# Transformer blocks with modulated norms, mixed attention and gated feed-forward layers

A Trainium2 kernel in raw Bass, and a series of changes to it. Each change is traced through the code, then its result is given.

The kernel keeps the activations in `x`, eight chunks of 128 features by 256 tokens, and walks a list of steps for norms, projections, attention and feed-forward layers. Weight pieces stream by DMA into the six slots of `raw`; ACT and DVE split each one that is not of kind "m" into the three slots of `whi` and `wlo`, and `triple` multiplies high and low parts on PE into PSUM. In `attention`, sixteen pairs of head and query block pass through `scores`, `weigh`, `turn` and `values`, with rows in `S`, their transposes in `PT`, and PSUM banks guarded by the list `free`. An instruction to be waited for raises its engine's semaphore, or for a DMA a separate one, through `done`, which returns a token of name and count, and `wait` makes an engine wait for that count. A token exists only once its instruction has been issued, so every wait points back to earlier code.

## The inputs

The reference program's inputs, by name, type and shape:

~~~text
x: float32 [1, 256, 1024]
c: float32 [1, 1024]
positions: int32 [1, 256]
mod_w: float32 [2, 1024, 9216]
mod_b: float32 [2, 9216]
norm_g: float32 [2, 3, 1024]
ffn_w_gate: float32 [2, 2, 1024, 2816]
ffn_w_up: float32 [2, 2, 1024, 2816]
ffn_w_down: float32 [2, 2, 2816, 1024]
fox_w_in: float32 [1, 1024, 3088]
fox_b_f: float32 [1, 16]
fox_q_g: float32 [1, 64]
fox_k_g: float32 [1, 64]
fox_w_out: float32 [1, 1024, 1024]
dil_w_in: float32 [1, 1024, 9216]
dil_q_g: float32 [1, 3, 64]
dil_k_g: float32 [1, 3, 64]
dil_w_out: float32 [1, 1024, 1024]
p_2: float32 [2, 1, 256, 256]
w_in_2: float32 [2, 1024, 6656]
na_rpb_2: float32 [2, 8, 15, 31]
ret_decay_f_2: float32 [2, 4]
ret_decay_b_2: float32 [2, 4]
w_branch_a_2: float32 [2, 512, 1024]
w_branch_b_2: float32 [2, 1024, 1024]
w_out_2: float32 [2, 1024, 1024]
ln1_g_2: float32 [2, 1024]
ln1_b_2: float32 [2, 1024]
w_up_2: float32 [2, 1024, 5632]
conv_w_2: float32 [2, 3, 5632]
conv_b_2: float32 [2, 5632]
w_down_2: float32 [2, 2816, 1024]
w_ple_gate_2: float32 [2, 1024, 1024]
w_ple_proj_2: float32 [2, 256, 1024]
ln2_g_2: float32 [2, 1024]
ln2_b_2: float32 [2, 1024]
~~~

## The kernel

This version passes the check below. Parts that the changes do not touch are left out, as marked.

~~~python
import math
from contextlib import ExitStack
import concourse.bass as bass
from concourse import mybir
F32 = mybir.dt.float32
F32R = mybir.dt.float32r
I32 = mybir.dt.int32
ALU = mybir.AluOpType
ACT = mybir.ActivationFunctionType
AX = mybir.AxisListType
P = 128
T = 256
D = 1024
NC = D // P
F = 2816
FB = F // P
RAW = 6
CONV = 3
PIECE = 2048
BIG = 1e30
ALPHA = 4.0 ** 0.25
class Sync:
# ... lines 23 to 28 left out
    def add(self, name):
        self.sem[name] = self.ctx.enter_context(self.nc.semaphore(name))
        self.count[name] = 0
    def done(self, ins, name, n=1):
        self.count[name] += n
        ins.then_inc(self.sem[name], n)
        return (name, self.count[name])
    def wait(self, eng, ename, *tokens):
        for tok in tokens:
            if tok is None:
                continue
            if isinstance(tok, list):
                self.wait(eng, ename, *tok)
                continue
            name, value = tok
            if self.seen.get((ename, name), 0) < value:
                eng.wait_ge(self.sem[name], value)
                self.seen[(ename, name)] = value
def build(nc, a, out):
    root = ExitStack()
    with root:
        sy = Sync(nc, root)
        for n in ("pe", "act", "dve", "pool", "ld", "st", "c", "a"):
            sy.add("s_" + n)
        for i in range(RAW):
            sy.add(f"s_raw{i}")
        class Eng:
            def __init__(self, eng, name):
                self.eng, self.name = eng, name
            def wait(self, *toks):
                sy.wait(self.eng, self.name, *toks)
            def done(self, ins):
                return sy.done(ins, "s_" + self.name)
        pe, act, dve, pool, sp = (Eng(nc.tensor, "pe"), Eng(nc.scalar, "act"), Eng(nc.vector, "dve"),
                                  Eng(nc.gpsimd, "pool"), Eng(nc.sync, "sp"))
        def last(e):
            return ("s_" + e.name, sy.count["s_" + e.name])
        def sb(name, shape, dt, ctx=root):
            return ctx.enter_context(nc.sbuf_tensor(name, shape, dt))
        raw = sb("raw", [P, RAW, PIECE], F32)
        whi = sb("whi", [P, CONV, PIECE], F32R)
        wlo = sb("wlo", [P, CONV, PIECE], F32R)
        x = sb("x", [P, NC, T], F32)
        xhi = sb("xhi", [P, NC, T], F32R)
        xlo = sb("xlo", [P, NC, T], F32R)
        ident = sb("ident", [P, P], F32)
        mean = sb("mean", [P, P], F32)
        ccol = sb("ccol", [P, NC], F32)
# ... lines 77 to 87 left out
        gs = sb("gs", [P, 3, NC], F32)
        epst = sb("epst", [P, 3], F32)
        sqb = sb("sqb", [P, 4, T], F32)
        st = sb("st", [P, 8], F32)
        ln = sb("ln", [P, 2, 4, NC], F32)
        ps = root.enter_context(nc.psum_tensor("ps", [P, 8, 512], F32))
        G0, G1, G2, G3, D0, D1, D2, D3 = range(8)
        free = [None] * 8
        def bank_wait(e, *banks):
            for b in banks:
                e.wait(free[b])
        def load(dst, src, *toks):
            pool.wait(*toks)
            return sy.done(nc.gpsimd.dma_start(dst, src), "s_ld", 16)
        def loads_done():
            return ("s_ld", sy.count["s_ld"])
        t_ccol = sy.done(nc.sync.dma_start(ccol[:, :], a["c"]), "s_c", 16)
        for dst, src in ((modb[:, :, :], a["mod_b"]), (ng[:, :, :], a["norm_g"]), (ident[:, :], a["k_ident"]),
                         (x[:, :, :], a["x"]), (inv[:, :, :], a["k_inv"]), (pos[:, :], a["positions"]),
                         (cw[:, :, :, :], a["conv"]), (rot[:, :, :, :], a["k_rot"]), (ln[:, :, :, :], a["ln"])):
            t_small = sy.done(nc.scalar.dma_start(dst, src), "s_a", 16)
        dve.done(nc.vector.memset(csil[:, :, :], 0.0))
# ... lines 110 to 112 left out
        pieces = []
        def plan(kind, srcs):
            pieces.append(dict(kind=kind, srcs=srcs))
        def kview(w, k0, k1, c0, c1):
            return w[k0 * P:k1 * P, c0:c1].rearrange("(k p) n -> p k n", p=P)
        def plan_unit(w, c0, c1=None, kind="w", nk=NC):
            for k0 in range(0, nk, 4):
                plan(kind, [((4, 512), 0, 512, kview(w, k0, k0 + 4, c0, c0 + 512))])
# ... lines 121 to 128 left out
        def plan_mod(i, u):
            plan_unit(a["mod_w"][i], 512 * u, kind="m")
# ... lines 131 to 143 left out
        steps = []
        def step(kind, **kw):
            steps.append(dict(kind=kind, **kw))
        def plan_first():
# ... lines 148 to 263 left out
        for s in steps:
            stream(s)
        state = dict(dma=0, conv=0, use=0, cslot=0)
        raw_free = [None] * RAW
        conv_free = [None] * CONV
        def emit_dma(p):
            slot = p % RAW
            sp.wait(raw_free[slot])
            n = 0
            for shape, c0, c1, src in pieces[p]["srcs"]:
                size = shape[0] * shape[1]
                v = raw[:, slot, 0:size].rearrange("p (k n) -> p k n", k=shape[0])[:, :, c0:c1]
                tok = sy.done(nc.sync.dma_start(v, src), f"s_raw{slot}", 16)
                n = size
            pieces[p]["landed"] = tok
            pieces[p]["n"] = n
            pieces[p]["slot"] = slot
        def emit_conv(p):
            pc = pieces[p]
            if pc["kind"] == "m":
                return
            slot, n = pc["slot"], pc["n"]
            c = state["cslot"] % CONV
            state["cslot"] += 1
            pc["c"] = c
            act.wait(pc["landed"], conv_free[c])
            t_hi = act.done(nc.scalar.activation(whi[:, c, 0:n], raw[:, slot, 0:n], ACT.Copy))
            dve.wait(t_hi, pc["landed"], conv_free[c])
            t_lo = dve.done(nc.vector.tensor_tensor(wlo[:, c, 0:n], raw[:, slot, 0:n],
                                                    whi[:, c, 0:n].bitcast(F32), ALU.subtract))
            raw_free[slot] = [t_hi, t_lo]
            pc["conv"] = [t_hi, t_lo]
        def ensure(ahead=CONV):
            use = state["use"]
            while state["conv"] < len(pieces):
                p = state["conv"]
                if p >= use + RAW or (pieces[p]["kind"] != "m" and
                                      sum(pieces[j]["kind"] != "m" for j in range(use, p)) >= ahead):
                    break
                if state["dma"] <= p:
                    emit_dma(state["dma"])
                    state["dma"] += 1
                    continue
                emit_conv(p)
                state["conv"] += 1
            while state["dma"] < len(pieces) and state["dma"] < use + RAW:
                emit_dma(state["dma"])
                state["dma"] += 1
        def next_piece(k, n, ahead=CONV):
            ensure(ahead)
            p = state["use"]
            pc = pieces[p]
            pe.wait(pc["conv"])
            c = pc["c"]
            vh = whi[:, c, 0:k * n].rearrange("p (k n) -> p k n", k=k)
            vl = wlo[:, c, 0:k * n].rearrange("p (k n) -> p k n", k=k)
            return vh, vl, pc
        def piece_used(pc, tok):
            if pc["kind"] == "m":
                raw_free[pc["slot"]] = tok
            else:
                conv_free[pc["c"]] = tok
            state["use"] += 1
        def raw_piece(k, n):
            ensure()
            pc = pieces[state["use"]]
            pe.wait(pc["landed"])
            return raw[:, pc["slot"], 0:k * n].rearrange("p (k n) -> p k n", k=k), pc
        deferred = []
        def run_deferred():
            while deferred:
                deferred.pop(0)()
        def mm(out_, l, r, start, stop):
            return nc.tensor.matmul(out_, l, r, start=start, stop=stop, skip_group_check=True)
        pair = [0]
        def next_pair():
            pair[0] ^= 1
            return (G2, G3) if pair[0] else (G0, G1)
        def triple(o, w, v, h, l, first, final):
            mm(o, w, h, first, False)
            mm(o, v, h, False, False)
            return mm(o, w, l, False, final)
        def feature_unit(ah, al, need, nk=NC, banks=None, tail=None):
            b0, b1 = banks or next_pair()
            pe.wait(free[b0], free[b1])
            for k0 in range(0, nk, 4):
                n = min(4, nk - k0)
                end = tail and k0 + 4 >= nk
                vh, vl, pc = next_piece(n, 512, 2 if end else CONV)
                def block(m, kk):
                    o = ps[:, b0 if m < 2 else b1, (m % 2) * T:(m % 2 + 1) * T]
                    return triple(o, vh[:, kk, m * P:(m + 1) * P], vl[:, kk, m * P:(m + 1) * P], ah[:, k0 + kk, :],
                                  al[:, k0 + kk, :], k0 + kk == 0 and m % 2 == 0, k0 + kk == nk - 1)
                if end:
                    for kk in range(n):
# ... lines 359 to 413 left out
        def mod_unit(i, u, bank):
            pe.wait(t_c, free[bank])
            for h in range(2):
                v, pc = raw_piece(4, 512)
                for kk in range(4):
                    ins = mm(ps[32 * kk:32 * kk + 32, bank, :], csil[:, 4 * h + kk, :], v[:, kk, :], h == 0, h == 1)
                tok = pe.done(ins)
                piece_used(pc, tok)
            run_deferred()
            act.wait(tok, mrow_free[0])
            t = act.done(nc.scalar.activation(mrow[:, :], ps[:, bank, :], ACT.Copy))
            free[bank] = t
            deferred.append(lambda: mod_turn(i, u, bank, t))
        def mod_turn(i, u, bank, t):
            pe.wait(t, free[bank], t_small)
            for m in range(4):
                ins = nc.tensor.transpose(ps[:, bank, m * P:(m + 1) * P], mrow[:, m * P:(m + 1) * P], ident[:, :])
            tok = pe.done(ins)
            mrow_free[0] = tok
            c0 = mod[:, 4 * u:4 * u + 4]
            dve.wait(tok, mod_tok.get(("used", u // 2)), t_small)
            t = dve.done(nc.vector.tensor_reduce(
                c0, ps[:, bank, :].rearrange("p (m g n) -> p m g n", m=4, g=4)[:, :, :, 0], AX.X, ALU.add))
            free[bank] = t
            dve.wait(t)
            t = dve.done(nc.vector.tensor_tensor(c0, c0, modb[:, i, 4 * u:4 * u + 4], ALU.add))
            s, kind = u // 6, (u % 6) // 2
            if u % 2:
                dve.wait(t)
                c0 = (3 * s + kind) * NC
                if kind == 1:
                    t = dve.done(nc.vector.scalar_tensor_tensor(
                        out=ascale[:, s, :], in0=mod[:, c0:c0 + NC], scalar=1.0, in1=ng[:, 3 * i + s, :],
                        op0=ALU.add, op1=ALU.mult))
                elif kind == 2:
                    t = dve.done(nc.vector.tensor_scalar(gs[:, s, :], mod[:, c0:c0 + NC], 1.0 if s == 1 else 0.5,
                                                         None, ALU.mult))
                mod_tok[(i, s, kind)] = t
        xt = [t_small] * NC
        xn_tok = [None] * NC
        def spread_columns(tok, bank):
            pe.wait(tok, free[bank], t_small)
            for t in range(2):
                ins = mm(ps[:, bank, t * P:(t + 1) * P], st[:, 2 + t:3 + t].to_broadcast([P, P]),
                         ident[:, :], t == 0, True)
            return pe.done(ins)
        def preload(func):
            act.wait(t_ones)
            act.done(nc.scalar.activation(st[:, 6:7], epst[:, 0:1], func))
        def square(m, tok):
            s = m % 4
            act.wait(tok, sq_free[s])
            return act.done(nc.scalar.activation(sqb[:, s, :], x[:, m, :], ACT.Square))
        def stat(m, tok, squares):
            pe.wait(tok, t_ones)
            if m == 0:
                pe.wait(free[G0])
            t = pe.done(mm(ps[:, G0, 0:T], mean[:, :], sqb[:, m % 4, :] if squares else x[:, m, :], m == 0,
                           m == NC - 1))
            if squares:
                sq_free[m % 4] = t
            return t
        def rstd_row(tok, eps, src=G0, dst=G1, between=None):
            dve.wait(tok, t_small)
            for t in range(2):
                td = dve.done(nc.vector.tensor_tensor_reduce(
                    junk[:, t, :], ps[:, src, t * P:(t + 1) * P], ident[:, :], 1.0, 0.0, ALU.mult, ALU.add,
                    st[:, 4 + t:5 + t]))
            free[src] = td
            act.wait(td, t_ones)
            ta = act.done(nc.scalar.activation(st[:, 0:2], st[:, 4:6], ACT.Sqrt, bias=epst[:, eps:eps + 1]))
            dve.wait(ta)
            tr = dve.done(nc.vector.reciprocal(st[:, 2:4], st[:, 0:2]))
            if between:
                between()
            return spread_columns(tr, dst)
        sq_free = [None] * 4
        junk = sb("junk", [P, 2, P], F32)
        nb_free = [None] * 4
        xread = [None]
        def split_chunk(m, src, tok):
            act.wait(tok, xread[0])
            th = act.done(nc.scalar.activation(xhi[:, m, :], src, ACT.Copy))
            dve.wait(th)
            tl = dve.done(nc.vector.tensor_tensor(xlo[:, m, :], src, xhi[:, m, :].bitcast(F32), ALU.subtract))
            xn_tok[m] = [th, tl]
            return tl
        class Tail:
            def __init__(self, update, mode, lag=2):
                self.update, self.mode, self.lag = update, mode, lag
# ... lines 504 to 515 left out
            def flush(self, left):
                while len(self.queue) > left:
                    for m, tok in self.queue.pop(0):
                        self.tok = stat(m, tok, self.mode == "square")
# ... lines 520 to 524 left out
        def norm(i, s, nbuf, tok, between=None):
# ... lines 526 to 535 left out
            for m in range(NC):
# ... lines 537 to 539 left out
                dve.wait(tb, nb_free[b], xt[m])
                t1 = dve.done(nc.vector.tensor_tensor(nbuf[:, b, :], x[:, m, :], ps[:, G1, 0:T], ALU.mult))
                act.wait(t1, am, bm, xread[0])
                sc, bi = ascale[:, s, m:m + 1], mod[:, c0 + m:c0 + m + 1]
                th = act.done(nc.scalar.activation(xhi[:, m, :], nbuf[:, b, :], ACT.Identity, scale=sc, bias=bi))
                tv = act.done(nc.scalar.activation(nbuf[:, b, :], nbuf[:, b, :], ACT.Identity, scale=sc, bias=bi))
                pend.append((m, b, th, tv))
                if len(pend) > 1:
                    low(*pend.pop(0))
            low(*pend.pop(0))
            free[G1] = t1
            mod_tok[("used", 3 * s)] = tv
            ensure()
        def need_x(kc):
            return xn_tok[kc]
# ... lines 555 to 573 left out
        def tag():
            tags[0] += 1
            return f"_{tags[0]}"
        def gateup(q):
# ... lines 578 to 582 left out
            free[b0] = ta
            dve.wait(ta, tok)
            td = dve.done(nc.vector.tensor_tensor(e2, e1, ps[:, b1, :], ALU.mult))
            free[b1] = td
            hidden_split(q, e2, td, s)
        def hidden_split(q, src, td, s):
            h = wk["hhi"][:, 2 * q:2 * q + 2, :].rearrange("p k n -> p (k n)")
            l = wk["hlo"][:, 2 * q:2 * q + 2, :].rearrange("p k n -> p (k n)")
            act.wait(td)
            th = act.done(nc.scalar.activation(h, src, ACT.Copy))
            dve.wait(th)
            tl = dve.done(nc.vector.tensor_tensor(l, src, h.bitcast(F32), ALU.subtract))
            wk["ef"][s] = tl
            wk["ht"][2 * q] = wk["ht"][2 * q + 1] = [th, tl]
        def down(q, tail=None):
            if q == 0:
                pe.wait(free[D0], free[D1], free[D2], free[D3])
            end = q == FB // 2 - 1
            vh, vl, pc = next_piece(2, 1024, 2 if end else CONV)
            hh, hl = wk["hhi"], wk["hlo"]
            def block(k, m):
                kk = k - 2 * q
                return triple(ps[:, D0 + m // 2, (m % 2) * T:(m % 2 + 1) * T], vh[:, kk, m * P:(m + 1) * P],
                              vl[:, kk, m * P:(m + 1) * P], hh[:, k, :], hl[:, k, :], k == 0 and m % 2 == 0,
                              k == FB - 1)
            if not end:
                for k in (2 * q, 2 * q + 1):
                    pe.wait(wk["ht"][k])
                    for m in range(NC):
                        ins = block(k, m)
                piece_used(pc, pe.done(ins))
                run_deferred()
                return
            pe.wait(wk["ht"][2 * q], wk["ht"][2 * q + 1])
            for b in range(4):
                for k in (2 * q, 2 * q + 1):
                    for m in (2 * b, 2 * b + 1):
                        ins = block(k, m)
                tok = pe.done(ins)
                wk["dt"][2 * b] = wk["dt"][2 * b + 1] = tok
                if b == 3:
                    piece_used(pc, tok)
                tail.step((2 * b, 2 * b + 1))
            tail.flush(0)
        def dblk(m):
            return ps[:, D0 + m // 2, (m % 2) * T:(m % 2 + 1) * T]
        def residual(i, s):
            def update(m):
                dve.wait(wk["dt"][m], mod_tok[(i, s, 2)], xt[m])
                xt[m] = dve.done(nc.vector.scalar_tensor_tensor(
                    out=x[:, m, :], in0=dblk(m), scalar=gs[:, s, m:m + 1], in1=x[:, m, :],
                    op0=ALU.mult, op1=ALU.add))
                free[D0 + m // 2] = xt[m]
            return update
        def out_unit(u, ah, al, need, tail=None):
            wk.setdefault("dt", [None] * NC)
            if u == 0:
                _, _, tok = feature_unit(ah, al, need, banks=(D0, D1))
                wk["dt"][0:4] = [tok] * 4
                return
            first = [True]
            def on_bank(b, tok):
                wk["dt"][4 + 2 * b] = wk["dt"][5 + 2 * b] = tok
                if first[0]:
                    first[0] = False
                    tail.step((0, 1))
                    tail.step((2, 3))
                tail.step((4 + 2 * b, 5 + 2 * b))
            feature_unit(ah, al, need, banks=(D2, D3), tail=on_bank)
            tail.flush(0)
        def attn_scratch(c, n):
            wk["S"] = sb("S" + tag(), [P, 3, n], F32, c)
            wk["PT"] = sb("PT" + tag(), [P, 4, n], F32, c)
            wk["nm"] = sb("nm" + tag(), [P, 16], F32, c)
            wk["rs"] = sb("rs" + tag(), [P, 16], F32, c)
            wk["ri"] = sb("ri" + tag(), [P, 16], F32, c)
            wk["afree"] = dict(s=[None] * 3, pt=[None] * 4)
        def attention(groups, klen, bias, emit, toks):
            seq = [(2 * c + w, qt) for c in range(4) for qt in range(2) for w in range(2)]
            rec = []
            S, PT, nm, rs, ri = wk["S"], wk["PT"], wk["nm"], wk["rs"], wk["ri"]
            pe.wait(toks)
            s_free, pt_free = wk["afree"]["s"], wk["afree"]["pt"]
            def scores(j):
                h, qt = seq[j]
                kl = klen(qt)
                b = D0 + 2 * (j % 2)
                pe.wait(free[b], free[b + 1])
                r, c = (h % 2) * 64, h // 2
                for g, (qT, kT, v) in enumerate(groups):
                    bk, off = b + (g * kl) // 512, (g * kl) % 512
                    ins = mm(ps[:, bk, off:off + kl], qT[r:r + 64, c, qt * P:(qt + 1) * P],
                             kT[r:r + 64, c, 0:kl], True, True)
                tok = pe.done(ins)
                n = kl * len(groups)
                s = j % 3
                sv = S[:, s, 0:n]
                pv = ps[:, b:b + 2, :].rearrange("p a n -> p (a n)")[:, 0:n]
                dve.wait(tok, s_free[s])
                td = dve.done(nc.vector.tensor_tensor_reduce(sv, pv, bias(h, qt), 1.0, 3e38, ALU.add, ALU.min,
                                                             nm[:, j:j + 1]))
                free[b] = free[b + 1] = td
                act.wait(td)
                ta = act.done(nc.scalar.activation(sv, sv, ACT.Exp, bias=nm[:, j:j + 1], scale=-1.0,
                                                   accum_out=rs[:, j:j + 1]))
                rec.append((sv, ta, n, kl))
            def weigh(j):
                sv, ta, n, kl = rec[j]
                dve.wait(ta)
                tr = dve.done(nc.vector.reciprocal(ri[:, j:j + 1], rs[:, j:j + 1]))
                dve.wait(tr)
                tn = dve.done(nc.vector.tensor_scalar(sv, sv, ri[:, j:j + 1], None, ALU.mult))
                rec[j] = (sv, tn, n, kl)
            def turn(j):
                sv, ta, n, kl = rec[j]
                bt = G0 if n > 512 else G0 + j % 2
                banks = (G0, G1) if n > 512 else (bt,)
                pe.wait(ta, t_small)
                bank_wait(pe, *banks)
                for b in range(n // P):
                    o = ps[:, bt + b // 4, (b % 4) * P:(b % 4 + 1) * P]
                    ins = nc.tensor.transpose(o, sv[:, b * P:(b + 1) * P], ident[:, :])
                tok = pe.done(ins)
                s_free[j % 3] = tok
                s = j % 4
                pv = ps[:, bt:bt + len(banks), :].rearrange("p a n -> p (a n)")[:, 0:n]
                act.wait(tok, pt_free[s])
                te = act.done(nc.scalar.activation(PT[:, s, 0:n], pv, ACT.Copy))
                for b in banks:
                    free[b] = te
                rec[j] = rec[j] + (te,)
            def values(j):
                h, qt = seq[j]
                c = h // 2
                bank = G2 + c % 2
                if qt == 0:
                    pe.wait(free[bank])
                pe.wait(rec[j - 1][4], rec[j][4])
                kl = rec[j][3]
                nb = kl // P
                tot = nb * len(groups)
                for b in range(tot):
                    g, kb = b // nb, b % nb
                    for w in range(2):
                        hd = 2 * c + w
                        ins = mm(ps[64 * w:64 * w + 64, bank, qt * P:(qt + 1) * P],
                                 groups[g][2][:, kb, hd * 64:(hd + 1) * 64],
                                 PT[:, (j - 1 + w) % 4, b * P:(b + 1) * P], b == 0, b == tot - 1)
                tok = pe.done(ins)
                pt_free[(j - 1) % 4] = pt_free[j % 4] = tok
                if qt == 1:
                    emit(c, bank, tok)
            n = len(seq)
            for j in range(n + 3):
                if j < n:
                    scores(j)
                if 0 <= j - 1 < n:
                    weigh(j - 1)
                if 0 <= j - 2 < n:
                    turn(j - 2)
                if j >= 4 and j % 2 == 0:
                    values(j - 3)
        def emit_split(hi, lo, res):
            def emit(c, bank, tok):
                act.wait(tok)
                th = act.done(nc.scalar.activation(hi[:, c, :], ps[:, bank, 0:T], ACT.Copy))
                dve.wait(th, tok)
                tl = dve.done(nc.vector.tensor_tensor(lo[:, c, :], ps[:, bank, 0:T], hi[:, c, :].bitcast(F32),
                                                      ALU.subtract))
                free[bank] = tl
                res[c] = [th, tl]
            return emit
        def emit_keep(dst, res):
            def emit(c, bank, tok):
                act.wait(tok)
                res[c] = act.done(nc.scalar.activation(dst[:, c, :], ps[:, bank, 0:T], ACT.Copy))
                free[bank] = res[c]
            return emit
        def mix_attention(hh, *args):
# ... lines 762 to 770 left out
            xn_tok[4:8] = res
        def turn_chunks(src, n, toks, banks, scale=None):
            pe.wait(toks, t_small)
            for b in banks:
                pe.wait(free[b])
            out_ = []
            for c in range(n):
                for t in range(2):
                    o = ps[:, banks[c // 2], (c % 2) * T + t * P:(c % 2) * T + (t + 1) * P]
                    ins = nc.tensor.transpose(o, src[:, t, c * P:(c + 1) * P], ident[:, :])
                out_.append(pe.done(ins))
            return out_
        def turn_split(src, n, toks, hi, lo, c0=0, banks=(G0, G1, G2, G3)):
            tk = turn_chunks(src, n, toks, banks[:n // 2])
            res = []
            for j in range(n // 2):
                b = banks[j]
                h = hi[:, c0 + 2 * j:c0 + 2 * j + 2, :].rearrange("p k n -> p (k n)")
                l = lo[:, c0 + 2 * j:c0 + 2 * j + 2, :].rearrange("p k n -> p (k n)")
# ... lines 790 to 796 left out
        def head_norm(b0, b1, tok, gain, dstT, turned=False):
            y = ps[:, b0:b0 + 2, :].rearrange("p t (h d) -> p (t h) d", d=64)
            tm, hs = wk["tm"], wk["hs"]
            act.wait(tok, wk["tmf"])
            ta = act.done(nc.scalar.activation(tm[:, :, :], ps[:, b0:b0 + 2, :], ACT.Square))
            dve.wait(ta)
            t1 = dve.done(nc.vector.tensor_reduce(hs[:, 0, :], tm[:, :, :].rearrange("p t (h d) -> p (t h) d", d=64),
                                                  AX.X, ALU.add))
# ... lines 805 to 873 left out
        def fox_f():
            b, _ = next_pair()
            pe.wait(free[b])
            vh, vl, pc = next_piece(NC, 16)
            for kc in range(NC):
                pe.wait(xn_tok[kc])
                ins = triple(ps[0:16, b, 0:T], vh[:, kc, :], vl[:, kc, :], xhi[:, kc, :], xlo[:, kc, :], kc == 0,
                             kc == NC - 1)
            tok = pe.done(ins)
            piece_used(pc, tok)
            fl = wk["fl"]
            z, t_, l_, o_ = fl[:, 0, :], fl[:, 1, :], fl[:, 2, :], fl[:, 3, :]
            act.wait(tok, wk["ldt"])
            t1 = act.done(nc.scalar.activation(z, ps[0:16, b, 0:T], ACT.Identity, bias=wk["bf"][:, 0:1]))
            free[b] = t1
            act.wait(t1)
            t2 = act.done(nc.scalar.activation(t_, z, ACT.Abs))
            act.wait(t2)
            t3 = act.done(nc.scalar.activation(t_, t_, ACT.Exp, scale=-1.0))
            act.wait(t3)
            t4 = act.done(nc.scalar.activation(l_, t_, ACT.Ln, bias=1.0))
            t0 = dve.done(nc.vector.memset(wk["cT"][:, :], 0.0))
            dve.wait(t4)
            t5 = dve.done(nc.vector.scalar_tensor_tensor(out=z, in0=z, scalar=0.0, in1=l_, op0=ALU.min,
                                                         op1=ALU.subtract))
            t6 = dve.done(nc.vector.memset(o_, 1.0))
            dve.wait(t5, t6, t0)
            wk["ct"] = dve.done(nc.vector.tensor_tensor_scan(wk["cT"][0:16, :], o_, z, 0.0, ALU.mult, ALU.add))
        def fox_bias(hh):
            pe.wait(wk["ct"], t_small)
            dve.wait(wk["ldt"], last(pe))
            for h in range(8):
                g = 8 * hh + h
# ... lines 907 to 958 left out
        def make_rope():
            tmp = ExitStack()
            rp = sb("rp", [P, 5, 2, 16], F32, tmp)
            posf = sb("posf", [P, 2], F32, tmp)
            V = nc.vector
            c1 = 6.28125
            c2 = 0.0019350051879882812
            c3 = 2 * math.pi - c1 - c2
            magic = 12582912.0
            ang = rp[:, 0, :, :]
            dve.wait(t_small)
            chain(lambda: V.tensor_copy(posf[:, :], pos[:, :]))
            for t in range(2):
                chain(lambda: V.tensor_scalar(rp[:, 0, t, :], inv[:, 0, :], posf[:, t:t + 1], None, ALU.mult))
            for w, (off, q, r) in enumerate(((0.25, 1, 2), (0.0, 3, 4))):
                n, d = rp[:, q, :, :], rp[:, r, :, :]
                chain(lambda: V.tensor_scalar(n, ang, 1.0 / (2 * math.pi), off, ALU.mult, ALU.add),
                      lambda: V.tensor_scalar(n, n, magic, None, ALU.add),
                      lambda: V.tensor_scalar(n, n, -magic, None, ALU.add),
                      lambda: V.scalar_tensor_tensor(out=d, in0=n, scalar=-c1, in1=ang, op0=ALU.mult, op1=ALU.add),
                      lambda: V.scalar_tensor_tensor(out=d, in0=n, scalar=-c2, in1=d, op0=ALU.mult, op1=ALU.add),
                      lambda: V.scalar_tensor_tensor(out=d, in0=n, scalar=-c3, in1=d, op0=ALU.mult, op1=ALU.add),
                      lambda: V.tensor_scalar(d, d, math.pi / 2 if w == 0 else 0.0, None, ALU.add),
                      lambda: V.tensor_scalar(d, d, 3.1415925, -3.1415925, ALU.min, ALU.max))
            act.wait(last(dve))
            act.done(nc.scalar.activation(rope[:, 0, :, :], rp[:, 2, :, :], ACT.Sin))
            t = act.done(nc.scalar.activation(rp[:, 0, :, :], rp[:, 4, :, :], ACT.Sin))
            dve.wait(t)
            wk["rt"] = dve.done(V.tensor_tensor(rope[:, 1, :, :], rp[:, 0, :, :], inv[:, 1, :].unsqueeze(1)
                                                .to_broadcast([P, 2, 16]), ALU.mult))
            tmp.close()
# ... lines 990 to 1005 left out
        def layer_norm(i, j, nxt, tok):
            preload(ACT.Sqrt)
            for m in range(NC):
                dve.wait(tok, xt[m])
                xt[m] = dve.done(nc.vector.tensor_tensor(x[:, m, :], x[:, m, :], ps[:, G0, 0:T], ALU.subtract))
                pe.wait(square(m, xt[m]))
                if m == 0:
                    pe.wait(free[G1])
                tk = pe.done(mm(ps[:, G1, 0:T], mean[:, :], sqb[:, m % 4, :], m == 0, m == NC - 1))
                sq_free[m % 4] = tk
            free[G0] = xt[-1]
            tb = rstd_row(tk, 1, G1, G0)
            pend = []
            def low(m, th):
                dve.wait(th, xt[m])
                xn_tok[m] = [th, dve.done(nc.vector.tensor_tensor(xlo[:, m, :], x[:, m, :],
                                                                  xhi[:, m, :].bitcast(F32), ALU.subtract))]
            for m in range(NC):
                if m == 4:
                    ensure(2)
                dve.wait(tb, xt[m])
                t1 = dve.done(nc.vector.tensor_tensor(x[:, m, :], x[:, m, :], ps[:, G0, 0:T], ALU.mult))
                act.wait(t1, t_small)
                g, b = ln[:, i, 2 * j, m:m + 1], ln[:, i, 2 * j + 1, m:m + 1]
                if nxt:
                    act.wait(xread[0])
                    th = act.done(nc.scalar.activation(xhi[:, m, :], x[:, m, :], ACT.Identity, scale=g, bias=b))
                xt[m] = act.done(nc.scalar.activation(x[:, m, :], x[:, m, :], ACT.Identity, scale=g, bias=b))
                if nxt:
                    pend.append((m, th))
                    if len(pend) > 1:
                        low(*pend.pop(0))
            if nxt:
                low(*pend.pop(0))
            free[G0] = t1
            ensure()
        def na_begin(i):
            c = enter()
            wk["ctx"] = c
            wk["yahi"] = sb("yahi" + tag(), [P, 4, T], F32R, c)
            wk["yalo"] = sb("yalo" + tag(), [P, 4, T], F32R, c)
            wk["sg"] = sb("sg" + tag(), [P, 2, 2, 1024], F32, c)
            wk["sgt"] = [[None, None], [None, None]]
            n = ExitStack()
            wk["nctx"] = n
            wk["at"] = []
            wk["qT"] = sb("nqT" + tag(), [P, 4, T], F32, n)
            wk["kT"] = sb("nkT" + tag(), [P, 4, T], F32, n)
            wk["v"] = sb("nv" + tag(), [P, 2, 512], F32, n)
            wk["bias"] = sb("nbias" + tag(), [P, 8, 2, T], F32, n)
            attn_scratch(n, T)
            load(wk["bias"][:, :, :, :], a["na_rpb_2"][i])
            pool.wait(loads_done())
            wk["at"].append(pool.done(nc.gpsimd.tensor_scalar(wk["bias"][:, :, :, :], wk["bias"][:, :, :, :], -1.0,
                                                              None, ALU.mult)))
# ... lines 1061 to 1126 left out
        def ret_in(u):
            b0, b1, tok = token_unit(need_x)
            if u < 2:
# ... lines 1130 to 1148 left out
                dst = (wk["qT"], wk["kT"])[u]
                def turn():
                    tk = turn_chunks(wk["tm"], 4, t4, (D0, D1))
                    act.wait(tk[-1])
                    te = act.done(nc.scalar.activation(dst[:, :, :], ps[:, D0:D0 + 2, :].rearrange(
                        "p b (c n) -> p (b c) n", c=2), ACT.Copy, scale=1.0 if u == 0 else 128.0 ** -0.5))
                    free[D0] = free[D1] = te
                    wk["tmf"] = tk[-1]
                    wk["at"].append(te)
# ... lines 1158 to 1166 left out
        def ret_out(h, nt):
            return ps[:, D2 + h % 2, nt * T:(nt + 1) * T]
# ... lines 1169 to 1264 left out
        def second_ffn_begin(i):
            wk["ctx"].close()
            ffn_begin()
            c = wk["ctx"]
            wk["cw"] = cw[:, i, :, :]
            wk["pT"] = sb("pT" + tag(), [P, 2, T], F32, c)
            wk["phi"] = sb("phi" + tag(), [P, 2, T], F32R, c)
            wk["plo"] = sb("plo" + tag(), [P, 2, T], F32R, c)
            wk["pg"] = sb("pg" + tag(), [P, 1024], F32, c)
            load(wk["pT"][:, :, :], a["p_2"][i])
            wk["ldt"] = loads_done()
            act.wait(wk["ldt"])
            th = act.done(nc.scalar.activation(wk["phi"][:, :, :], wk["pT"][:, :, :], ACT.Copy))
            dve.wait(th, wk["ldt"])
            tl = dve.done(nc.vector.tensor_tensor(wk["plo"][:, :, :], wk["pT"][:, :, :],
                                                  wk["phi"][:, :, :].bitcast(F32), ALU.subtract))
            wk["pt_"] = [th, tl]
            wk["pgf"] = None
# ... lines 1283 to 1301 left out
        def convup(q):
# ... lines 1303 to 1307 left out
            for side, b in ((0, b0), (1, b1)):
                act.wait(tok, wk["ef"][s], wk["ldt"])
                for k in range(2):
                    blk = 22 * side + 2 * q + k
                    ta = act.done(nc.scalar.activation(
                        e[side][:, s, k * T:(k + 1) * T], ps[:, b, k * T:(k + 1) * T], ACT.Identity,
                        scale=cw[:, 1, blk:blk + 1], bias=cw[:, 3, blk:blk + 1]))
                for k in range(2):
                    blk = 22 * side + 2 * q + k
                    y = ps[:, b, k * T:(k + 1) * T]
                    o = e[side][:, s, k * T:(k + 1) * T]
                    dve.wait(ta, tok)
                    t = dve.done(nc.vector.scalar_tensor_tensor(
                        out=o[:, 1:T], in0=y[:, 0:T - 1], scalar=cw[:, 0, blk:blk + 1], in1=o[:, 1:T],
                        op0=ALU.mult, op1=ALU.add))
                    dve.wait(t)
                    t = dve.done(nc.vector.scalar_tensor_tensor(
                        out=o[:, 0:T - 1], in0=y[:, 1:T], scalar=cw[:, 2, blk:blk + 1], in1=o[:, 0:T - 1],
                        op0=ALU.mult, op1=ALU.add))
                free[b] = t
                res.append(t)
            act.wait(res[0])
            ta = act.done(nc.scalar.activation(e[0][:, s, :], e[0][:, s, :], ACT.Gelu_apprx_tanh))
            dve.wait(ta, res[1])
            td = dve.done(nc.vector.tensor_tensor(e[1][:, s, :], e[0][:, s, :], e[1][:, s, :], ALU.mult))
            hidden_split(q, e[1][:, s, :], td, s)
        make_rope()
        tail = None
        for s in steps:
            k = s["kind"]
            i, u = s.get("i"), s.get("u")
            if k == "mod":
                mod_unit(i, u, s.get("bank", D3) - u % 2)
            elif k == "norm":
                run_deferred()
                if tail is None:
                    tail = Tail(lambda m: None, "square")
                    for m in range(0, NC, 2):
                        tail.step((m, m + 1))
                    tail.flush(0)
                if "ctx" in wk:
                    wk["ctx"].close()
                if s["s"] != 1:
                    ffn_begin()
# ... lines 1352 to 1354 left out
                    if i:
                        wk["nbuf"] = wk["v0"][:, :, :].rearrange("p t n -> p (t n)").rearrange("p (k n) -> p k n", k=4)
                md = s["m"]
                norm(i, s["s"], wk["nbuf"], tail.tok, (lambda: mod_unit(*md, D3 - md[1] % 2)) if md else None)
                if s["s"] == 1:
                    (dil_gain if i else fox_gain)()
            elif k == "gateup":
                gateup(s["q"])
            elif k == "down":
                if s["q"] == FB // 2 - 1:
                    tail = Tail(residual(i, 2 * s["j"]), "split" if (i, s["j"]) == (1, 1) else "square")
                down(s["q"], tail)
            elif k == "fox_f":
                fox_f()
            elif k == "fox_in":
                fox_in(s["hh"], s["r"])
            elif k == "fox_attn":
                fox_attn(s["hh"])
            elif k == "dil_in":
                dil_in(s["hh"], s["g"], s["r"])
            elif k == "dil_attn":
                dil_attn(s["hh"])
            elif k == "mix_out":
                if u == 1:
                    tail = Tail(residual(i, 1), "square")
                out_unit(u, xhi, xlo, need_x, tail)
            elif k == "sec_begin":
                wk["ctx"].close()
                na_begin(i)
            elif k == "na_in":
                na_in(u)
            elif k == "na_attn":
                na_attn()
                ret_begin(i)
            elif k == "ret_in":
                ret_in(u)
            elif k == "ret":
                ret(s["h"])
            elif k == "ret_end":
                ret_end()
            elif k == "gate":
                gate(u, s["b"])
            elif k == "branch":
                branch(u, s["b"])
            elif k == "wout":
                if u == 1:
                    tail = Tail(update_ln, "mean")
                out_unit(u, wk["mhi"], wk["mlo"], lambda kc: wk["mt"][kc], tail)
            elif k == "ln":
                layer_norm(i, s["j"], s["j"] == 0 or i == 0, tail.tok)
                if s["j"] == 0:
                    second_ffn_begin(i)
            elif k == "plegate":
                plegate(u)
            elif k == "pleproj":
                pleproj(u)
            elif k == "convup":
                convup(s["q"])
            elif k == "down2":
                if s["q"] == FB // 2 - 1:
                    tail = Tail(update_plain, "mean")
                down(s["q"], tail)
        wk["ctx"].close()
        for m in range(NC):
            sp.wait(xt[m])
            t = sy.done(nc.sync.dma_start(out[:, m, :], x[:, m, :]), "s_st", 16)
        sp.wait(t)
def constants():
    import numpy as np
# ... lines 1424 to 1448 left out
    def col(v, n):
        return np.ascontiguousarray(v.reshape(v.shape[:-1] + (n, P)))
# ... lines 1451 to 1483 left out
def kernel(**inputs):
# ... lines 1485 to 1489 left out
    args = {n[3:]: nc.dram_tensor(n, v.shape, mybir.dt.from_np(v.dtype), kind="ExternalInput").ap()
            for n, v in arrays.items()}
    out = nc.dram_tensor("out_x", (P, NC, T), F32, kind="ExternalOutput").ap()
# ... lines 1493 to 1497 left out
~~~

## The check

Each version is built for the chip and then run in the instruction-level simulator with its race detector on. The run must end, and the outputs must be finite and agree with the reference within bounds. A version can fail by a data race (a PSUM bank conflict among them), a semaphore race, a deadlock, NaN or inf, wrong values, a read of memory that it has not written, or a refusal by the build. The simulator fills memory that was never written with NaN and refuses most reads of bytes that still belong to an earlier tile.

## Change 1, to the kernel above

~~~diff
--- before.py
+++ after.py
@@ -695,21 +695,17 @@
                 rec[j] = (sv, tn, n, kl)
             def turn(j):
                 sv, ta, n, kl = rec[j]
-                bt = G0 if n > 512 else G0 + j % 2
-                banks = (G0, G1) if n > 512 else (bt,)
-                pe.wait(ta, t_small)
-                bank_wait(pe, *banks)
+                pe.wait(ta, free[G0], free[G1], t_small)
                 for b in range(n // P):
-                    o = ps[:, bt + b // 4, (b % 4) * P:(b % 4 + 1) * P]
+                    o = ps[:, G0 + b // 4, (b % 4) * P:(b % 4 + 1) * P]
                     ins = nc.tensor.transpose(o, sv[:, b * P:(b + 1) * P], ident[:, :])
                 tok = pe.done(ins)
-                s_free[j % 3] = tok
+                s_free[j % 2] = tok
                 s = j % 4
-                pv = ps[:, bt:bt + len(banks), :].rearrange("p a n -> p (a n)")[:, 0:n]
+                pv = ps[:, G0:G0 + 2, :].rearrange("p a n -> p (a n)")[:, 0:n]
                 act.wait(tok, pt_free[s])
                 te = act.done(nc.scalar.activation(PT[:, s, 0:n], pv, ACT.Copy))
-                for b in banks:
-                    free[b] = te
+                free[G0] = free[G1] = te
                 rec[j] = rec[j] + (te,)
             def values(j):
                 h, qt = seq[j]
~~~

The change makes turn always use G0 and G1 together, instead of one bank by parity for short rows, and files its token in s_free[j % 2] while S keeps three slots. Two things are to be checked: whether each write of an S slot in scores follows the transposes that last read it, and whether each turn's transposes into G0 and G1 follow the previous copy to PT.

`scores(j)` writes slot `j % 3` on DVE behind `dve.wait(tok, s_free[s])`. The last reader of that slot is `turn(j - 3)`, issued in iteration j - 1. Tokens now go to entries 0 and 1 only: `s_free[2]` stays `None`, and at j = 6 `s_free[0]` holds the token of `turn(2)`, although slot 0 was last read by `turn(3)`. The other operand, `tok`, counts the matmuls of `scores(j)`, which PE receives after those transposes. The Trainium skill's page "TensorE: Matmul & The Clock Gate" calls a transpose a matmul in transpose mode and states that matmuls complete in program order. The wait on `tok` therefore covers `turn(j - 3)` for all three slots.

Each `turn` passes `free[G0]` and `free[G1]` to `pe.wait` and then stores `te`, the token of the copy to `PT`, in both. The next `turn` waits for that copy whether its blocks fill G0 alone (`b // 4` is 0) or reach G1. Both old tokens were waited for before being replaced, so no earlier reader is lost.

Verdict: it passes the check.

Result: the version passed the check.

## Change 2, on top of change 1

~~~diff
--- before.py
+++ after.py
@@ -44,7 +44,7 @@
             if self.seen.get((ename, name), 0) < value:
                 eng.wait_ge(self.sem[name], value)
                 self.seen[(ename, name)] = value
-def build(nc, a, out):
+def build(nc, a, out, dump=None):
     root = ExitStack()
     with root:
         sy = Sync(nc, root)
@@ -295,11 +295,8 @@
             pc["conv"] = [t_hi, t_lo]
         def ensure(ahead=CONV):
             use = state["use"]
-            while state["conv"] < len(pieces):
+            while state["conv"] < len(pieces) and state["conv"] < use + ahead:
                 p = state["conv"]
-                if p >= use + RAW or (pieces[p]["kind"] != "m" and
-                                      sum(pieces[j]["kind"] != "m" for j in range(use, p)) >= ahead):
-                    break
                 if state["dma"] <= p:
                     emit_dma(state["dma"])
                     state["dma"] += 1
@@ -459,7 +456,7 @@
             return pe.done(ins)
         def preload(func):
             act.wait(t_ones)
-            act.done(nc.scalar.activation(st[:, 6:7], epst[:, 0:1], func))
+            act.done(nc.scalar.activation(junk[:, 0:1], epst[:, 0:1], func))
         def square(m, tok):
             s = m % 4
             act.wait(tok, sq_free[s])
@@ -477,7 +474,7 @@
             dve.wait(tok, t_small)
             for t in range(2):
                 td = dve.done(nc.vector.tensor_tensor_reduce(
-                    junk[:, t, :], ps[:, src, t * P:(t + 1) * P], ident[:, :], 1.0, 0.0, ALU.mult, ALU.add,
+                    junk[:, :], ps[:, src, t * P:(t + 1) * P], ident[:, :], 1.0, 0.0, ALU.mult, ALU.add,
                     st[:, 4 + t:5 + t]))
             free[src] = td
             act.wait(td, t_ones)
@@ -488,7 +485,7 @@
                 between()
             return spread_columns(tr, dst)
         sq_free = [None] * 4
-        junk = sb("junk", [P, 2, P], F32)
+        junk = sb("junk", [P, P], F32)
         nb_free = [None] * 4
         xread = [None]
         def split_chunk(m, src, tok):
@@ -651,12 +648,12 @@
             feature_unit(ah, al, need, banks=(D2, D3), tail=on_bank)
             tail.flush(0)
         def attn_scratch(c, n):
-            wk["S"] = sb("S" + tag(), [P, 3, n], F32, c)
+            wk["S"] = sb("S" + tag(), [P, 2, n], F32, c)
             wk["PT"] = sb("PT" + tag(), [P, 4, n], F32, c)
             wk["nm"] = sb("nm" + tag(), [P, 16], F32, c)
             wk["rs"] = sb("rs" + tag(), [P, 16], F32, c)
             wk["ri"] = sb("ri" + tag(), [P, 16], F32, c)
-            wk["afree"] = dict(s=[None] * 3, pt=[None] * 4)
+            wk["afree"] = dict(s=[None] * 2, pt=[None] * 4)
         def attention(groups, klen, bias, emit, toks):
             seq = [(2 * c + w, qt) for c in range(4) for qt in range(2) for w in range(2)]
             rec = []
@@ -675,7 +672,7 @@
                              kT[r:r + 64, c, 0:kl], True, True)
                 tok = pe.done(ins)
                 n = kl * len(groups)
-                s = j % 3
+                s = j % 2
                 sv = S[:, s, 0:n]
                 pv = ps[:, b:b + 2, :].rearrange("p a n -> p (a n)")[:, 0:n]
                 dve.wait(tok, s_free[s])
@@ -729,15 +726,15 @@
                 if qt == 1:
                     emit(c, bank, tok)
             n = len(seq)
-            for j in range(n + 3):
+            for j in range(n + 4):
                 if j < n:
                     scores(j)
                 if 0 <= j - 1 < n:
                     weigh(j - 1)
-                if 0 <= j - 2 < n:
-                    turn(j - 2)
-                if j >= 4 and j % 2 == 0:
-                    values(j - 3)
+                    turn(j - 1)
+                if j >= 3 and (j - 3) % 2 == 0 and j - 2 < n:
+                    values(j - 2)
+            return None
         def emit_split(hi, lo, res):
             def emit(c, bank, tok):
                 act.wait(tok)
@@ -1327,11 +1324,15 @@
             dve.wait(ta, res[1])
             td = dve.done(nc.vector.tensor_tensor(e[1][:, s, :], e[0][:, s, :], e[1][:, s, :], ALU.mult))
             hidden_split(q, e[1][:, s, :], td, s)
+        def note(name):
+            if dump:
+                dump(name, x, sy, sp, [last(pe), last(act), last(dve)], nc)
         make_rope()
         tail = None
         for s in steps:
             k = s["kind"]
             i, u = s.get("i"), s.get("u")
+            note(s)
             if k == "mod":
                 mod_unit(i, u, s.get("bank", D3) - u % 2)
             elif k == "norm":
@@ -1360,6 +1361,8 @@
                 if s["q"] == FB // 2 - 1:
                     tail = Tail(residual(i, 2 * s["j"]), "split" if (i, s["j"]) == (1, 1) else "square")
                 down(s["q"], tail)
+                if s["q"] == FB // 2 - 1:
+                    note(f"x{i}{2 * s['j']}")
             elif k == "fox_f":
                 fox_f()
             elif k == "fox_in":
@@ -1374,6 +1377,8 @@
                 if u == 1:
                     tail = Tail(residual(i, 1), "square")
                 out_unit(u, xhi, xlo, need_x, tail)
+                if u == 1:
+                    note(f"x{i}1")
             elif k == "sec_begin":
                 wk["ctx"].close()
                 na_begin(i)
@@ -1398,6 +1403,7 @@
                 out_unit(u, wk["mhi"], wk["mlo"], lambda kc: wk["mt"][kc], tail)
             elif k == "ln":
                 layer_norm(i, s["j"], s["j"] == 0 or i == 0, tail.tok)
+                note(f"l{i}{s['j']}")
                 if s["j"] == 0:
                     second_ffn_begin(i)
             elif k == "plegate":
~~~

The change shrinks junk to one [P, P] row that preload also writes, cuts S to two slots, issues turn and values one iteration earlier, simplifies ensure and adds dump hooks. Two things are to be checked: whether all writes of junk, by preload and both tensor_tensor_reduce calls of rstd_row, are ordered by waits, and whether each S slot is read by turn before scores rewrites it.

`preload` writes `junk[:, 0:1]` on ACT. In `layer_norm`, `square` follows it on ACT, PE waits for `square`, and DVE waits for PE through `dve.wait(tok, t_small)`; a later ACT write has `act.wait(td, t_ones)` before it. Within `rstd_row`, however, that DVE wait stands above `for t in range(2)`. The pass t = 0 writes all 128 columns of `junk[:, :]`, and t = 1 writes the same 128. `dve.done` only raises the count, and no wait lies between. The Trainium skill's page "VectorE: DVE Perf Modes" states that a Vector instruction that is not held starts before the earlier one has finished, and all operands here start at partition 0, so nothing holds it.

`scores(j)` writes slot `j % 2`. Its last reader, `turn(j - 2)`, is issued in iteration j - 1 and filed in the same entry `s_free[j % 2]`, which DVE waits for, so the slots hold.

The second write of `junk` in `rstd_row` races the first. No printed line reads `junk`, and the sums go to separate columns of `st`, so a chip's numbers would not be harmed; the check still counts the race.

Verdict: it fails with a data race.

Result: the version failed with a data race.

~~~text
RaceCondition: Single-core race (core 0)
WRITE(junk) without proper synchronization with prior op WRITE(junk) which is DVE instruction #34, but this WRITE is only synchronized with DVE instructions through #33.
Prior Instruction I-265 : DVE TENSOR_TENSOR_REDUCE wait:S[s_dve]>=33 out=[dt.float32@junk_set:[[128, 128], [1, 128]], dt.float32@st_set+4:[[8, 128], [1, 1]]] in=[dt.float32@ps_set:[[4096, 128], [1, 128]], dt.float32@ident_set:[[128, 128], [1, 128]], 0, 1] isa_opcode=174 verify=True op_name=TENSOR_TENSOR_REDUCE rd1_en=True subdim=0 shape=CustomDveShape.TTSS imm2=0.0 row=1 perf_max=0 stateful=False 
[cut]
~~~

## Change 3, on top of change 1

This one passes the check and is taken as given; later changes start from it.

~~~diff
--- before.py
+++ after.py
@@ -44,7 +44,7 @@
             if self.seen.get((ename, name), 0) < value:
                 eng.wait_ge(self.sem[name], value)
                 self.seen[(ename, name)] = value
-def build(nc, a, out):
+def build(nc, a, out, dump=None):
     root = ExitStack()
     with root:
         sy = Sync(nc, root)
@@ -295,11 +295,8 @@
             pc["conv"] = [t_hi, t_lo]
         def ensure(ahead=CONV):
             use = state["use"]
-            while state["conv"] < len(pieces):
+            while state["conv"] < len(pieces) and state["conv"] < use + ahead:
                 p = state["conv"]
-                if p >= use + RAW or (pieces[p]["kind"] != "m" and
-                                      sum(pieces[j]["kind"] != "m" for j in range(use, p)) >= ahead):
-                    break
                 if state["dma"] <= p:
                     emit_dma(state["dma"])
                     state["dma"] += 1
@@ -651,12 +648,12 @@
             feature_unit(ah, al, need, banks=(D2, D3), tail=on_bank)
             tail.flush(0)
         def attn_scratch(c, n):
-            wk["S"] = sb("S" + tag(), [P, 3, n], F32, c)
+            wk["S"] = sb("S" + tag(), [P, 2, n], F32, c)
             wk["PT"] = sb("PT" + tag(), [P, 4, n], F32, c)
             wk["nm"] = sb("nm" + tag(), [P, 16], F32, c)
             wk["rs"] = sb("rs" + tag(), [P, 16], F32, c)
             wk["ri"] = sb("ri" + tag(), [P, 16], F32, c)
-            wk["afree"] = dict(s=[None] * 3, pt=[None] * 4)
+            wk["afree"] = dict(s=[None] * 2, pt=[None] * 4)
         def attention(groups, klen, bias, emit, toks):
             seq = [(2 * c + w, qt) for c in range(4) for qt in range(2) for w in range(2)]
             rec = []
@@ -675,7 +672,7 @@
                              kT[r:r + 64, c, 0:kl], True, True)
                 tok = pe.done(ins)
                 n = kl * len(groups)
-                s = j % 3
+                s = j % 2
                 sv = S[:, s, 0:n]
                 pv = ps[:, b:b + 2, :].rearrange("p a n -> p (a n)")[:, 0:n]
                 dve.wait(tok, s_free[s])
@@ -729,15 +726,15 @@
                 if qt == 1:
                     emit(c, bank, tok)
             n = len(seq)
-            for j in range(n + 3):
+            for j in range(n + 4):
                 if j < n:
                     scores(j)
                 if 0 <= j - 1 < n:
                     weigh(j - 1)
-                if 0 <= j - 2 < n:
-                    turn(j - 2)
-                if j >= 4 and j % 2 == 0:
-                    values(j - 3)
+                    turn(j - 1)
+                if j >= 3 and (j - 3) % 2 == 0 and j - 2 < n:
+                    values(j - 2)
+            return None
         def emit_split(hi, lo, res):
             def emit(c, bank, tok):
                 act.wait(tok)
@@ -1327,11 +1324,15 @@
             dve.wait(ta, res[1])
             td = dve.done(nc.vector.tensor_tensor(e[1][:, s, :], e[0][:, s, :], e[1][:, s, :], ALU.mult))
             hidden_split(q, e[1][:, s, :], td, s)
+        def note(name):
+            if dump:
+                dump(name, x, sy, sp, [last(pe), last(act), last(dve)], nc)
         make_rope()
         tail = None
         for s in steps:
             k = s["kind"]
             i, u = s.get("i"), s.get("u")
+            note(s)
             if k == "mod":
                 mod_unit(i, u, s.get("bank", D3) - u % 2)
             elif k == "norm":
@@ -1360,6 +1361,8 @@
                 if s["q"] == FB // 2 - 1:
                     tail = Tail(residual(i, 2 * s["j"]), "split" if (i, s["j"]) == (1, 1) else "square")
                 down(s["q"], tail)
+                if s["q"] == FB // 2 - 1:
+                    note(f"x{i}{2 * s['j']}")
             elif k == "fox_f":
                 fox_f()
             elif k == "fox_in":
@@ -1374,6 +1377,8 @@
                 if u == 1:
                     tail = Tail(residual(i, 1), "square")
                 out_unit(u, xhi, xlo, need_x, tail)
+                if u == 1:
+                    note(f"x{i}1")
             elif k == "sec_begin":
                 wk["ctx"].close()
                 na_begin(i)
@@ -1398,6 +1403,7 @@
                 out_unit(u, wk["mhi"], wk["mlo"], lambda kc: wk["mt"][kc], tail)
             elif k == "ln":
                 layer_norm(i, s["j"], s["j"] == 0 or i == 0, tail.tok)
+                note(f"l{i}{s['j']}")
                 if s["j"] == 0:
                     second_ffn_begin(i)
             elif k == "plegate":
~~~

## Change 4, on top of change 3

~~~diff
--- before.py
+++ after.py
@@ -731,10 +731,10 @@
                     scores(j)
                 if 0 <= j - 1 < n:
                     weigh(j - 1)
-                    turn(j - 1)
-                if j >= 3 and (j - 3) % 2 == 0 and j - 2 < n:
-                    values(j - 2)
-            return None
+                if 0 <= j - 2 < n:
+                    turn(j - 2)
+                if j >= 4 and j % 2 == 0:
+                    values(j - 3)
         def emit_split(hi, lo, res):
             def emit(c, bank, tok):
                 act.wait(tok)
~~~

The change issues turn and values one iteration later, while S keeps two slots and the loop still runs over range(n + 4). Two things are to be checked: whether the transposes of index j - 2 read their S slot before scores(j) writes slot j % 2, and whether values runs once for each pair, with both PT copies already recorded in rec.

Iteration j now issues `scores(j)`, `weigh(j - 1)` and then `turn(j - 2)`. With two slots, `scores(j)` writes `S` slot `j % 2`, which holds the row of index j - 2. At j = 2 that is slot 0, where `weigh(0)` left its normalised row in iteration 1. The DVE write waits for `tok`, the matmuls of `scores(2)`, and for `s_free[0]`, which is `None` in a fresh scratch.

The transposes of `turn(0)` enter the PE queue after the `scores(2)` matmuls, so `tok` does not count them. They wait for `weigh(0)`, their banks and `t_small`; none of these orders them against the new write. From j = 4 on, `s_free[j % 2]` holds only `turn(j - 4)`. DVE can thus replace the row while PE reads it, and `PT` would receive another head's or query's scores.

`values(j - 3)` runs for even j from 4 to 18, giving 1, 3, up to 15, each once inside `range(n + 4)`. `turn` has recorded indices through j - 2 by then, so this place holds. The write of `S` in `scores` races the transposes in `turn`.

Verdict: it fails with a data race.

Result: the version failed with a data race.

~~~text
RaceCondition: Single-core race (core 0)
WRITE(S_6) without proper synchronization with prior op READ(S_6) which is PE instruction #1988, but this WRITE is only synchronized with PE instructions through #1987.
Prior Instruction I-3225 :  PE Matmult wait:S[s_dve]>=201 out=[dt.float32@ps_set:[[4096, 128], [1, 128]]] in=[dt.float32@ident_set:[[128, 128], [1, 128]], dt.float32@S_6_set:[[512, 128], [1, 128]]] start_tensor_calc=True stop_tensor_calc=True is_transpose=True tile_size=(128, 128) tile_position=(0, 0)  update:S[s_pe]++1
[cut]
~~~
